# A change to a kernel

A Trainium2 kernel in raw Bass. Each change is traced through the code before it is run; then its result is given, and at the end why.

## The inputs

From the reference program:

~~~python
D_MODEL = 1024
BATCH = 1
SEQ = 512
DEPTH = 2
N_MIXERS = 2
N_RWKV_LAYERS = (DEPTH + N_MIXERS - 1) // N_MIXERS
N_DIFF_LAYERS = DEPTH // N_MIXERS
NORM_EPS = 1e-6
RW_HEAD = 64
RW_HEADS = D_MODEL // RW_HEAD
RW_WIDTH = RW_HEADS * RW_HEAD
RW_N_PROJ = 4
RW_N_MIX = 6
DECAY_LORA = max(32, int(round(1.8 * D_MODEL ** 0.5 / 32)) * 32)
ICLR_LORA = max(32, int(round(1.8 * D_MODEL ** 0.5 / 32)) * 32)
GN_EPS = 64e-5
DA_HEADS = 8
DA_QK_DIM = D_MODEL // DA_HEADS // 2
DA_V_DIM = 2 * DA_QK_DIM
DA_WIDTH = DA_HEADS * DA_V_DIM
DA_SUBLN_EPS = 1e-5
ROPE_THETA = 10000.0
Q_BLOCK = 128
PLE_DIM = 256
N_A_LAYERS = DEPTH // 2
N_B_LAYERS = DEPTH - N_A_LAYERS
CONV_WIDTH = 3
N_HEADS = 8
HEAD_DIM = 64
ATT_WIDTH = N_HEADS * HEAD_DIM
RMS_EPS = 1e-6
_drawn_inputs = setup_inputs
def setup_inputs(seed=0):
    out = dict(first_inputs(seed))
    for name, value in second_inputs(seed + 1).items():
        if name != "x":
            out[name + "_2"] = value
    return out
def setup_inputs(seed=0):
    import zlib
    import numpy as np
    out = dict(_drawn_inputs(seed))
    spreads = {}
    factors = {'rw_w1': 8.0,
     'rw_w2': 8.0,
     'rw_ln_b': 4.214,
     'da_lq1': 5.644,
     'da_lk1': 8.0,
     'da_lq2': 4.533,
     'da_lk2': 7.668,
     'pe_norm': 3.185,
     'norm_kv_2': 8.0,
     'norm_b_2': 7.831,
     'norm_f_2': 2.868}
    for name, (base, spread) in spreads.items():
        noise = np.random.default_rng([zlib.crc32(name.encode()), seed]).standard_normal(out[name].shape)
        drawn = base * np.exp(spread * noise) if base else spread * noise
        out[name] = __import__('jax').numpy.asarray(drawn.astype(out[name].dtype))
    for name, factor in factors.items():
        out[name] = (out[name] * factor).astype(out[name].dtype)
    return out
~~~

## The kernel

This version passes the check below. Parts that the changes do not touch are left out, as marked.

~~~python
import math
from contextlib import ExitStack
import numpy as np
import concourse.bass as bass
from concourse import mybir
P = 128
F32 = mybir.dt.float32
F32R = mybir.dt.float32r
ALU = mybir.AluOpType
ACT = mybir.ActivationFunctionType
AX = mybir.AxisListType
TOK = 512
DM = 1024
NT = DM // P
# ... lines 15 to 28 left out
(G_RW, MU_R, MU_K, MU_V, MU_G, MU_W, MU_A, W0, A0, K_K, K_A, R_K, LN_W, LN_B, G_DA,
# ... lines 30 to 41 left out
def constant_tables():
# ... lines 43 to 76 left out
    keep = np.ones((P, TOK), np.float32)
    keep[:, ::CH] = 0.0
    return {"consts": consts, "spread_heads": spread_heads, "spread_rows": spread_rows,
            "rope_table": np.ascontiguousarray(rope), "keep": keep}
RUN_PLE = ((0, 0), (34, 40))
RUN_K, RUN_R, RUN_V, RUN_GATE = (2, 8), (10, 16), (18, 24), (26, 32)
RUN_RWO, RUN_PE0 = (36, 48), (44, 56)
RUN_DA, RUN_DG = (52, 64), (76, 88)
RUN_DAO, RUN_PE1 = (84, 96), (92, 104)
RUN_CC, RUN_CX, RUN_CB, RUN_CG = (100, 112), (108, 120), (116, 128), (124, 136)
RUN_CO, RUN_SB, RUN_BO = (132, 144), (140, 152), (156, 168)
# ... lines 88 to 92 left out
A_K, A_R, A_V, A_GATE, A_RWO, A_PE0, A_DA, A_DAO, A_PE1, A_CONV, A_CO, A_KV, A_QG, A_BO = range(0, 14 * NT, NT)
# ... lines 94 to 98 left out
class Clock:
    def __init__(self, eng, sem):
        self.eng, self.sem, self.n, self.trip = eng, sem, 0, None
# ... lines 102 to 107 left out
    def step(self, ins):
        ins.then_inc(self.sem, 1)
        self.n += 1
        self.eng.wait_ge(self.sem, self.n if self.trip is None else self.trip * self.per + self.n)
# ... lines 112 to 120 left out
def row(buf, j):
    return buf[:, j, :] if isinstance(j, int) else buf[:, bass.ds(j, 1), :]
def emit(nc, ctx, a, out):
    base = (nc.sbuf_base + 31) // 32 * 32
    at = [0]
# ... lines 126 to 129 left out
    def resident(name, shape, dtype=F32):
        t = place(name, shape, dtype, at[0])
        at[0] += (int(np.prod(shape[1:])) * 4 + 31) // 32 * 32
        return t
    CST = resident("consts", [P, CONST_W])
    PRM = resident("params", [P, 256])
    STAT_KA = PRM[:, 216:216 + NT]
    NST = PRM[:, 224:224 + 2 * TT]
    G_TWO = PRM[:, 240:240 + NT]
# ... lines 139 to 143 left out
    a_at = at[0]
    AHI = resident("a_hi", [P, NT, TOK], F32R)
    ALO = resident("a_lo", [P, NT, TOK], F32R)
    x_at = at[0]
    XT = resident("x_t", [P, NT, TOK])
    RB = resident("rstd", [P, TOK])
    SQ = resident("squares", [P, 2, TOK])
    ACC = resident("sum_squares", [P, TOK])
    arena = at[0]
# ... lines 153 to 223 left out
    PS = ctx.enter_context(nc.psum_tensor("banks", [P, 8, TOK], F32))
    BANK = [PS[:, n, :] for n in range(8)]
    made = {}
    def sem(name):
        if name not in made:
            made[name] = ctx.enter_context(nc.semaphore(name))
        return made[name]
# ... lines 231 to 262 left out
    def prm(g, j=0):
        c = g * NT + j
        return PRM[:, c:c + 1] if isinstance(c, int) else PRM[:, bass.ds(c, 1)]
# ... lines 266 to 281 left out
    def _(sp):
# ... lines 283 to 316 left out
        sp.dma_start(KEEP[:, :], a["keep"]).then_inc(sem("tables_in"), 16)
# ... lines 318 to 337 left out
        sp.dma_start(D_XT.rearrange("j p t -> p j t"), XT[:, :, :]).then_inc(sem("x_spilled"), 16)
# ... lines 339 to 409 left out
        sp.dma_start(XT[:, :, :], D_XT.rearrange("j p t -> p j t")).then_inc(sem("x_spilled"), 16)
# ... lines 411 to 418 left out
        weights(a["pe_w_gate"][0], RUN_PE0[0], 1)
        sp.wait_ge(sem("act_ready"), A_RWO + NT)
# ... lines 421 to 425 left out
        weights(a["pe_w_gate"][0], RUN_PE0[0] + 4, 1, DM // 2)
# ... lines 427 to 434 left out
        weights(a["pe_w_gate"][1], RUN_PE1[0], 1)
        sp.wait_ge(sem("act_ready"), A_DAO + NT)
        sp.dma_start(PP[:, :, :], D_PLE[1].rearrange("j p t -> p j t")).then_inc(sem("pp_in"), 16)
        weights(a["pe_w_gate"][1], RUN_PE1[0] + 4, 1, DM // 2)
        win = a["w_in_a_2"][0]
        weights(win, RUN_CC[0], 2, 1 * DM)
# ... lines 441 to 459 left out
    def _(pool):
# ... lines 461 to 474 left out
        low, up = slice(0, CH), slice(CH, P)
        def place_kt(c):
            if c:
                pool.wait_ge(sem("w_mm"), c)
            for h, hp in enumerate((low, up)):
                pool.tensor_copy(XA[hp, :, h, :], KRX[hp, 0, :, chunk(c)]).then_inc(sem("kt_placed"), 1)
                pool.wait_ge(sem("kt_placed"), 2 * c + h + 1)
        def place_v(dst, n):
            for h, hp in enumerate((up, low)):
# ... lines 484 to 498 left out
        def scale_state(c):
            pool.wait_ge(sem("state_done"), 2 * c)
            for h, hp in enumerate((low, up)):
# ... lines 502 to 530 left out
    def _(pe):
        def split_product(dst, g_slot, block_at, k_act, first, last, buf=0):
            hi, lo = block_at(WHI[:, g_slot]), block_at(WLO[:, g_slot])
            a_hi, a_lo = ACTS[buf]
# ... lines 535 to 612 left out
        def rw_slot(s, middle=None):
            run, j = divmod(s, NT)
# ... lines 615 to 617 left out
            for k in range(NT):
                if j == 0:
                    pe.wait_ge(sem("act_ready"), A_K + NT * run + k + 1)
# ... lines 621 to 623 left out
                if k == 3 and middle is not None:
                    middle()
            last.then_inc(sem("mm_done"), 1)
        low, up = slice(0, CH), slice(CH, P)
        def lora_in(k):
            for n, (mix, rows_) in enumerate(((MIXW, low), (MIXA, up))):
# ... lines 630 to 632 left out
        def lora_out(j):
# ... lines 634 to 637 left out
            for n, rows_ in enumerate((low, up)):
# ... lines 639 to 672 left out
        def block_a(j):
# ... lines 674 to 676 left out
            for m in range(TT):
                o = slice(m * CH, (m + 1) * CH)
                for q, rows_ in enumerate((low, up)):
                    for h, hp in enumerate((low, up)):
# ... lines 681 to 740 left out
        def products(c, g):
# ... lines 742 to 745 left out
            for m4 in range(4):
                j, o = 4 * g + m4, slice(m4 * P, (m4 + 1) * P)
                kr = [KRX[hp, :, j, chunk(c)] for hp in (low, up)]
                for rows_, even, odd in ((low, 0, 1), (up, 1, 0)):
                    pe.matmul(xb[0][rows_, o], NKX[low, even, j, chunk(c)], kr[0], start=True, stop=True, skip_group_check=True)
# ... lines 751 to 758 left out
        def w_of(c):
# ... lines 760 to 764 left out
            for j in range(NT):
                for h, hp in enumerate((low, up)):
# ... lines 767 to 793 left out
        def u_of(c):
            pe.wait_ge(sem("corner_kept"), 4 * (c // 2) + 4)
            pe.wait_ge(sem("w_kept"), 2 * c + 2)
            for j in range(NT):
                for h, hp in enumerate((low, up)):
# ... lines 799 to 801 left out
        def s_of(c):
# ... lines 803 to 805 left out
            for j in range(NT):
                for h, hp in enumerate((low, up)):
# ... lines 808 to 810 left out
        def y_at(h, j):
            return YB[h][(low, up)[(h + j) % 2]][:, tile_cols(j)]
        def y_state(c):
# ... lines 814 to 818 left out
            for j in range(NT):
                for h, hp in enumerate((low, up)):
# ... lines 821 to 885 left out
        for n in range(2, 5):
            second_embedding(n)
        pe.wait_ge(sem("gn_rstd"), 2)
        def root_spread(j):
            head_spread(BANK[4 + j % 4], SPREADHR2, RKC2, j).then_inc(sem("gn_bcast"), 1)
        def bonus_add(j):
            pe.wait_ge(sem("gn_scaled"), j + 1)
            pe.matmul(BANK[4 + j % 4], IDENT, BVT[:, j, :], start=False, stop=True, skip_group_check=True
                      ).then_inc(sem("gn_bcast"), 1)
        for j in range(4):
            root_spread(j)
        second_embedding(5)
        second_embedding(6)
        bonus_add(2)
        second_embedding(7)
        def after_wait(k):
            if k < 4:
                root_spread(4 + k)
        def after_step(k):
            if k + 3 < NT:
                bonus_add(k + 3)
        def whole_slot(run, j, a0, buf, middle=None, ahead=None, behind=None):
            g, n = run[0] + j, run[1] + j
            low_ready(pe, g + 1)
            if run == RUN_DAO and j < 3:
                pe.wait_ge(sem("bank_free"), RUN_DAO[1] - (1 if j == 0 else 0))
            else:
                pe.wait_ge(sem("bank_free"), n - 3)
            if run == RUN_RWO and j < 4:
                pe.wait_ge(sem("ple_kept"), NT + (1, 5, 6, 4)[j])
            for k in range(NT):
                if j == 0:
                    pe.wait_ge(sem("act_ready"), a0 + k + 1)
                if ahead is not None:
                    ahead(k)
                last = split_product(BANK[j % 4], g % 2, lambda w, k=k: w[:, k, :], k, k == 0, k == NT - 1, buf)
                if behind is not None:
                    behind(k)
                if k == 2 and middle is not None:
                    middle()
# ... lines 926 to 934 stand in the diff
        g0, n0 = RUN_DA
        sums, spread = norm_rows(16, 6)
        def da_dense(first, last):
            for at in range(first, last):
                i, k = divmod(at, NT)
                if at == NT:
                    sums()
                if at == NT + 3:
                    spread()
                if k == 0:
                    low_ready(pe, g0 + i + 1)
                    pe.wait_ge(sem("bank_free"), n0 + i - (3 if i < 3 else 2))
                if i == 0:
                    pe.wait_ge(sem("act_ready"), A_DA + k + 1)
                m = split_product(BANK[i % 3], i % 2, lambda w, k=k: w[:, k, :], k, k == 0, k == NT - 1)
                if k == NT - 1:
                    m.then_inc(sem("mm_done"), 1)
        def scores(s):
            j, q = divmod(s, TT)
            if s == 0:
                pe.wait_ge(sem("rstd_kept"), 2)
                pe.wait_ge(sem("bank_free"), n0)
            else:
                pe.wait_ge(sem("exp_done"), 2 * s)
            pe.wait_ge(sem("rope_done"), 2 * j + 2)
            w = (q + 1) * P
            for comp in range(2):
                cp = slice(comp * CH, (comp + 1) * CH)
                m = pe.matmul(PS[:, 3 + comp, 0:w], DQT[cp, j, q * P:(q + 1) * P], DKT[cp, j, 0:w], start=True, stop=True)
            m.then_inc(sem("score_mm"), 1)
        def turn_v(j):
            pe.wait_ge(sem("v_staged"), j + 1)
            if j:
                pe.wait_ge(sem("att_turned"), 4 * j - 1)
            turn_four(BANK[5], [VSTAGE[:, j % 2, t * P:(t + 1) * P] for t in range(TT)]).then_inc(sem("v_mm"), 1)
        def turns(s):
            j, q = divmod(s, TT)
            pe.wait_ge(sem("att_done"), s + 1)
            if s >= 2:
                pe.wait_ge(sem("att_turned"), s - 1)
            pe.wait_ge(sem("v_turned"), j + 1)
            for t in range(q + 1):
                m = pe.transpose(BANK[5 + s % 2][:, t * P:(t + 1) * P], ATT[:, s % 2, t * P:(t + 1) * P], IDENT)
            m.then_inc(sem("turn_mm"), 1)
        def values(s):
            j, q = divmod(s, TT)
            pe.wait_ge(sem("att_turned"), s + 1)
            if q == 0 and j:
                pe.wait_ge(sem("head_out"), j)
            for t in range(q + 1):
                m = pe.matmul(BANK[7][:, q * P:(q + 1) * P], DV[:, t, j * P:(j + 1) * P], ATTT[:, s % 2, t * P:(t + 1) * P],
# ... lines 986 to 1029 left out
        run_of(RUN_PE1, A_PE1, 0, norm=norm_rows(24, 8))
        run_of(RUN_CC, A_CONV, 1, 4 * NT, norm=norm_rows(32, 11, True))
# ... lines 1032 to 1034 left out
        def sb_dense(first, last):
            for at in range(first, min(last, len(SB_SLOTS) * NT)):
                i, k = divmod(at, NT)
                if at == NT:
                    sums()
                if at == NT + 3:
# ... lines 1041 to 1047 left out
                if i < 2:
                    pe.wait_ge(sem("act_ready"), (A_KV, A_QG)[i] + k + 1)
# ... lines 1050 to 1093 left out
        for tick in range(SB_TICKS):
            at = 6 * tick
# ... lines 1096 to 1101 left out
            sb_dense(at, at + 2)
# ... lines 1103 to 1106 left out
            sb_dense(at + 2, at + 4)
            if 6 <= tick < SB_STEPS + 6:
                turn_weights(tick - 6, 1)
            sb_dense(at + 4, at + 6)
        g0, n0 = RUN_BO
        pe.wait_ge(sem("bank_free"), n0)
# ... lines 1113 to 1120 left out
        for u in range(4):
            low_ready(pe, g0 + u + 1)
            for m2 in range(2):
                j = 2 * u + m2
                if j >= 4:
                    pe.wait_ge(sem("bank_free"), n0 + j - 3)
                for k in range(HT4):
                    if j == 0:
                        pe.wait_ge(sem("act_ready"), A_BO + k + 1)
# ... lines 1130 to 1140 left out
        pe.wait_ge(sem("bank_free"), n0 + 5)
# ... lines 1142 to 1144 left out
    def _(act):
        def hi(g, trip=0):
# ... lines 1147 to 1149 left out
            act.activation(WHI[:, g % 2], WRAW[:, g % 4], ACT.Copy).then_inc(sem("hi_done"), 1)
        def keep_tile(j):
            act.wait_ge(sem("x_turned"), j + 1)
            act.activation(XT[:, j, :], BANK[j % 6], ACT.Copy).then_inc(sem("xt_kept"), 1)
# ... lines 1154 to 1162 left out
        def keep_rstd(dst, n, src):
            act.wait_ge(sem("norm_spread"), n)
            act.activation(dst, src, ACT.Copy).then_inc(sem("rstd_kept"), 1)
        for g, name in ((G_RW, "rw_norm"), (W0, "rw_w0"), (A0, "rw_a0"), (K_K, "rw_k_k"), (K_A, "rw_k_a"),
                        (LN_W, "rw_ln_w"), (LN_B, "rw_ln_b"), (G_DA, "da_norm")):
# ... lines 1168 to 1172 left out
        own = Clock(act, sem("act_chain"))
# ... lines 1174 to 1180 left out
        def keep_ple(n):
# ... lines 1182 to 1184 left out
            act.activation(PLEOUT[:, n % 4, :], BANK[n % 4], ACT.Copy).then_inc(sem("ple_kept"), 1)
        def split_mix(run, k, src):
            n = run * NT + k
            if run:
                if k < NT - 1:
                    act.wait_ge(sem("a_free"), (run - 1) * (NT - 1) + k + 1)
                else:
                    act.wait_ge(sem("mm_done"), RUN_K[1] + run * NT)
            act.wait_ge(sem("mix_done"), n + 1)
            act.activation(AHI[:, k, :], src, ACT.Copy).then_inc(sem("hi_act"), 1)
# ... lines 1195 to 1198 left out
        def split_p(t):
            act.wait_ge(sem("rows_turned"), t + 2)
            dst = AHI2[:, 4 + t, :] if t < 2 else P1S[:, 0, t - 2, :]
            act.activation(dst, BANK[2 + t], ACT.Copy).then_inc(sem("p_hi"), 1)
        def own_key(k):
# ... lines 1204 to 1207 left out
            else:
                act.wait_ge(sem("act_ready"), A_K + k - 2)
# ... lines 1210 to 1231 left out
        def keep_k(j):
            act.wait_ge(sem("mm_done"), RUN_K[1] + j + 1)
            act.activation(KRX[:, 0, j, :], BANK[j % 4], ACT.Copy)
            if j >= 4:
                act.wait_ge(sem("kk_mm"), 1)
            act.activation(TMP[:, j % 4, :], BANK[j % 4], ACT.Square, scale=prm(K_K, j)).then_inc(sem("kk_squared"), 1)
        def sigmoids(j):
# ... lines 1239 to 1241 left out
            act.activation(SIG[:, j % 2, :], BANK[4], ACT.Sigmoid, bias=prm(W0, j)).then_inc(sem("sig_done"), 1)
            act.activation(NKX[:, 0, j, :], BANK[5], ACT.Sigmoid, bias=prm(A0, j)).then_inc(sem("sig_done"), 1)
        for j in range(NT):
# ... lines 1245 to 1253 left out
            if j == 0:
                act.wait_ge(sem("tables_in"), 64)
                act.activation(SPREADHR[:, :, :], SPREADH[:, :, :], ACT.Copy)
            if j >= 4:
                if j == 4:
                    act.wait_ge(sem("lora_mm"), NT)
                    act.activation(LT[0:CH, :], BANK[6][0:CH, :], ACT.Tanh).then_inc(sem("lora_act"), 1)
                    act.activation(LT[CH:P, :], BANK[6][CH:P, :], ACT.Copy).then_inc(sem("lora_act"), 1)
# ... lines 1262 to 1290 left out
        def k_factor(j):
            if j:
                act.wait_ge(sem("el_done"), j)
            act.activation(RB[:, :], NKX[:, 0, j, :], ACT.Identity, bias=STAT_KA[:, j:j + 1], scale=prm(K_A, j)
                           ).then_inc(sem("k_factor"), 1)
        def keep_a(j):
# ... lines 1297 to 1299 left out
            act.activation(SQ[:, j % 2, :].rearrange("p (h e) -> p h e", h=2), PS[:, 4:6, 0:TT * CH], ACT.Copy
# ... lines 1301 to 1317 left out
        def keep_v(j):
# ... lines 1319 to 1325 left out
            act.activation(TMP[:, j % 2, :], BANK[j % 4], ACT.Copy).then_inc(sem("v_kept"), 1)
        low, up = slice(0, CH), slice(CH, P)
        def stack_v(j):
# ... lines 1329 to 1331 left out
            for q, rows_ in enumerate((low, up)):
                for h, dst in enumerate((up, low)):
                    act.activation(to[dst, q], src[rows_, :, h, :], ACT.Copy).then_inc(sem("v_stacked"), 1)
# ... lines 1335 to 1375 left out
        def keep(dst, src, done):
            act.activation(dst, src, ACT.Copy).then_inc(sem(done), 1)
        def keep_rows(c, g):
# ... lines 1379 to 1384 left out
            keep(dst[:, :, 0, :], src[:, :, 0, :], "rows_kept")
            keep(dst[low, :, 1, :], src[up, :, 1, :], "rows_kept")
            keep(dst[up, :, 1, :], src[low, :, 1, :], "rows_kept")
        def keep_first_corner(pair, h):
            act.wait_ge(sem("corner_mm"), 2 * pair + 1)
            keep(TRT[block_rows(h, 1)].rearrange("p n j t -> p (n j t)"), BANK[4 - h][block_rows(h, 1)], "corner_kept")
        def keep_second_corner(pair, h):
            act.wait_ge(sem("corner_mm"), 2 * pair + 2)
            dst = TRI0[block_rows(h, 0)] if pair == 0 else TRI1[block_rows(h, 0), 2 * pair - 2:2 * pair]
            keep(dst[:, :, :, BL:CH], BANK[4 - h][block_rows(h, 0)].rearrange("p (n j t) -> p n j t", j=NT, t=BL), "corner_kept")
        def keep_y(c):
            act.wait_ge(sem("yx_mm"), c + 1)
            for h, done in enumerate(("y_even", "y_odd")):
                for par in range(2):
                    src = BANK[6 + h][(low, up)[(h + par) % 2]].rearrange("p (j e t) -> p e j t", e=2, t=CH)
                    keep(YT[(low, up)[h], par::2, c * CH:(c + 1) * CH], src[:, par], done)
# ... lines 1401 to 1403 left out
        for c in range(NC):
            act.wait_ge(sem("w_mm"), c + 1)
            keep(WX[low], BANK[3][low], "w_kept")
            if c == 0:
                keep_second_corner(0, 0)
            else:
                keep_y(c - 1)
            act.wait_ge(sem("u_mm"), c + 1)
            if c == 0:
                act.wait_ge(sem("v_placed"), 4)
            keep(UV[low, :, 0, :], BANK[4][low], "u_kept")
            pair = (c + 1) // 2 if c % 2 and c + 1 < NC else 0
            if c + 2 < NC:
                keep_rows(c + 1, 0)
            if pair:
                for h in range(2):
                    keep_first_corner(pair, h)
            if c + 2 < NC:
                keep_rows(c + 1, 1)
            if pair:
                for h in range(2):
                    keep_second_corner(pair, h)
            if c in (4, 6):
                hi(RUN_PLE[1][0] + (c - 4) // 2)
        keep_y(NC - 1)
        for j in range(NT):
            act.wait_ge(sem("gn_center"), j + 1)
            act.activation(GSQ[:, j, :], gn_bank(j), ACT.Square).then_inc(sem("gn_squared"), 1)
        act.wait_ge(sem("gn_in"), 32)
        act.activation(SPREADHR2[:, :, :], SPREADH2[:, :, :], ACT.Copy)
        act.wait_ge(sem("gn_mm"), 2)
        own.step(act.activation(RK2[:, :], BANK[6], ACT.Ln, bias=eps(1), scale=1.0 / CH))
        own.step(act.activation(RK2[:, :], RK2[:, :], ACT.Exp, scale=-0.5))
        act.activation(RKS2[:, :], RK2[:, :], ACT.Identity, scale=SIGN).then_inc(sem("gn_rstd"), 1)
        def split(buf, k, src, scale=None):
            if scale is None:
                m = act.activation(ACTS[buf][0][:, k, :], src, ACT.Copy)
            else:
                m = act.activation(ACTS[buf][0][:, k, :], src, ACT.Identity, scale=scale)
            m.then_inc(sem("hi_act"), 1)
        def square_tile(n, src):
            if n >= 2:
                act.wait_ge(sem("acc_done"), n - 1)
            act.activation(BANK[5 + n % 2], src, ACT.Square).then_inc(sem("sq_done"), 1)
        def embed(run, load, n0, buf, gain):
            for j in range(NT):
                act.wait_ge(sem("gate_scaled"), NT * load + j + 1)
                act.activation(BANK[j % 4], BANK[j % 4], ACT.Sigmoid).then_inc(sem("ple_gate"), 1)
# ... lines 1452 to 1459 stand in the diff
            if n >= 4:
                act.wait_ge(sem(f"ple_out{n % 4}"), 48)
            act.activation(P1OUT[:, n % 4, :], BANK[SECOND_BANKS[n]], ACT.Copy).then_inc(sem("ple_kept"), 1)
        keep_second(2)
        keep_second(3)
        hi(RUN_RWO[0])
        keep_second(4)
        for k in range(NT):
            if k < 2:
                act.wait_ge(sem("gn_done"), k + 1)
            else:
                act.wait_ge(sem("gn_bcast"), (5, 7, 9, 11, 13, 14)[k - 2])
            split(0, k, BANK[4 + k % 4])
            if k < 3:
                keep_second(5 + k)
            if k == 4:
                hi(RUN_RWO[0] + 1)
        act.preload_act_table_set("sqrt_and_others")
        for j in range(NT):
            if j:
                hi(RUN_RWO[0] + j + 1)
            act.wait_ge(sem("bank_free"), RUN_RWO[1] + j + 1)
            split(1, j, XT[:, j, :], prm(G_PE0, j))
            square_tile(j, XT[:, j, :])
        hi(RUN_PE0[0] + 1)
        rows_root(2, TT)
        hi(RUN_PE0[0] + 2)
        keep_rstd(RB[:, :], 2, BANK[4])
        embed(RUN_PE0, 0, 8, 0, lambda j: prm(G_DA, j))
        act.preload_act_table_set("sqrt_and_others")
        rows_root(3, TT)
        hi(RUN_DA[0] + 2)
        g0, n0 = RUN_DA
        def rotate(n):
            j, which = divmod(n, 2)
            act.wait_ge(sem("mm_done"), n0 + 3 * j + which + 1)
            if n >= 2:
                act.wait_ge(sem("rope_done"), n)
            for q in range(2 if n == 1 else 4):
                m = act.activation(rotated_tile(n)[32 * (q ^ 1):32 * (q ^ 1) + 32, :],
                                   BANK[(3 * j + which) % 3][32 * q:32 * q + 32, :], ACT.Copy)
            m.then_inc(sem("rotated"), 1)
        rotate(0)
        keep_rstd(RB[:, :], 3, BANK[4])
        act.wait_ge(sem("da_in"), 96)
        act.activation(SPREADR[:, :, :], SPREAD[:, :, :], ACT.Copy)
        act.wait_ge(sem("lambda_sums"), 2)
        act.activation(STAT[:, 2, 2:4], STAT[:, 2, 0:2], ACT.Exp).then_inc(sem("lambda_sums"), 1)
        def keep_v(j):
            act.wait_ge(sem("v_mm"), j + 1)
            act.activation(DV[:, :, j * P:(j + 1) * P], BANK[5].rearrange("p (t d) -> p t d", t=TT), ACT.Copy
                           ).then_inc(sem("v_turned"), 1)
        def exps(s):
            w = (s % TT + 1) * P
            act.wait_ge(sem("neg_max"), s + 1)
            for comp in range(2):
                act.activation(ES[:, s % 2, comp, 0:w], PS[:, 3 + comp, 0:w], ACT.Exp,
                               bias=STAT[:, s % 2, 2 + comp:3 + comp], scale=QK_SCALE,
                               accum_out=STAT[:, s % 2, 4 + comp:5 + comp]).then_inc(sem("exp_done"), 1)
        def keep_att(s):
            w = (s % TT + 1) * P
            act.wait_ge(sem("turn_mm"), s + 1)
            if s >= 2:
                act.wait_ge(sem("value_mm"), s - 1)
            act.activation(ATTT[:, s % 2, 0:w], BANK[5 + s % 2][:, 0:w], ACT.Copy).then_inc(sem("att_turned"), 1)
        for tick in range(DA_STEPS + 4):
            p, q = divmod(tick, 4)
            if q == 0 and p:
                hi(g0 + 3 * p + 1)
            if tick >= 4:
                exps(tick - 4)
# ... lines 1531 to 1547 left out
            act.activation(DGT[:, j, :], DGT[:, j, :], ACT.Silu).then_inc(sem("dg_done"), 1)
        def split_sub(k):
            act.wait_ge(sem("sub_done"), k + 1)
            split(1, k, DQT[:, k, :])
        hi(g0 + 28)
        keep_att(DA_STEPS - 1)
        for j in range(4):
            sub_square(j)
        for j in range(3):
            d_gate(j)
        hi(g0 + 29)
        for j in range(4, NT):
            sub_square(j)
        d_gate(3)
        hi(g0 + 30)
        act.wait_ge(sem("sub_mm"), 2)
        act.activation(RK8[:, :], BANK[3], ACT.Sqrt, bias=eps(2), scale=1.0 / P).then_inc(sem("sub_rstd"), 1)
        d_gate(4)
        act.wait_ge(sem("sub_rstd"), 2)
        act.activation(RK8H[:, :], RK8[:, :], ACT.Copy).then_inc(sem("sub_rstd"), 1)
        hi(g0 + 31)
        d_gate(5)
        hi(g0 + 32)
        for k in range(4):
            split_sub(k)
        d_gate(6)
        for k in range(4, 6):
            split_sub(k)
        d_gate(7)
        hi(g0 + 33)
        for k in range(6, NT):
            split_sub(k)
        act.preload_act_table_set("sqrt_and_others")
        for j in range(NT):
            if j:
                hi(RUN_DAO[0] + j + 1)
            act.wait_ge(sem("bank_free"), RUN_DAO[1] + j + 1)
            split(0, j, XT[:, j, :], prm(G_PE1, j))
            square_tile(16 + j, XT[:, j, :])
        hi(RUN_PE1[0] + 1)
        rows_root(4, TT)
        hi(RUN_PE1[0] + 2)
        keep_rstd(RB[:, :], 4, BANK[4])
        embed(RUN_PE1, 1, 24, 1, lambda j: G_TWO[:, j:j + 1])
        act.preload_act_table_set("sqrt_and_others")
        rows_root(5, 2 * TT)
        keep_rstd(RB2[:, :], 5, BANK[7])
        keep_rstd(RB[:, :], 6, BANK[4])
        for u in range(3 * NT):
            hi(RUN_CC[0] + u + 2)
        for j in range(NT):
            hi(RUN_CG[0] + j + 2)
            act.wait_ge(sem("gate_scaled"), 2 * NT + j + 1)
            act.activation(BANK[j % 4], BANK[j % 4], ACT.Silu).then_inc(sem("cg_done"), 1)
            act.wait_ge(sem("conv_done"), j + 1)
            split(0, j, CV[:, j, :])
        act.preload_act_table_set("sqrt_and_others")
        for j in range(NT):
            hi(RUN_CO[0] + j + 2)
            act.wait_ge(sem("bank_free"), RUN_CO[1] + j + 1)
            split(1, j, XT[:, j, :], prm(G_KV, j))
            square_tile(32 + j, XT[:, j, :])
        g0, n0 = RUN_SB
        def split_qg(k):
            split(0, k, XT[:, k, :], prm(G_B, k))
        for k in range(6):
            split_qg(k)
        hi(g0 + 2)
        for k in range(6, NT):
            split_qg(k)
        rows_root(6, TT)
        keep_rstd(RB[:, :], 7, BANK[4])
        act.preload_act_table_set("natural_log_exp_and_others")
        def weights_of(s):
            w = (sb_step(s)[1] + 1) * P
            act.wait_ge(sem("z_free"), s + 1)
            if s >= 2:
                act.wait_ge(sem("wturn_mm"), 2 * s - 2)
            act.activation(SATT[:, s % 2, :, 0:w], SSUF[:, s % 2, :, 0:w], ACT.Exp).then_inc(sem("weights_done"), 1)
        def keep_weights(s):
            w = (sb_step(s)[1] + 1) * P
            act.wait_ge(sem("wturn_mm"), 2 * s + 1)
            act.activation(SATTT[:, s % 2, 0, 0:w], BANK[6][:, 0:w], ACT.Copy).then_inc(sem("weights_turned"), 1)
        def keep_sv(j):
            act.wait_ge(sem("sv_mm"), j + 1)
            act.activation(SV[:, :, j * P:(j + 1) * P], BANK[6].rearrange("p (t d) -> p t d", t=TT), ACT.Copy
                           ).then_inc(sem("sv_turned"), 1)
        def gate_of(j):
            act.wait_ge(sem("bank_free"), n0 + 12 + j + 1)
            act.activation(SGT[:, j, :], SGT[:, j, :], ACT.Silu).then_inc(sem("sg_done"), 1)
        def split_pair(k):
            act.wait_ge(sem("pair_gated"), k + 1)
            split(1, k, SQT[:, k, :])
# ... lines 1641 to 1678 left out
        n0 = RUN_BO[1]
        for j in range(NT):
            act.wait_ge(sem("bank_free"), n0 + j + 1)
# ... lines 1682 to 1685 left out
            act.activation(SQ[:, j % 2, :], XT[:, j, :], ACT.Square).then_inc(sem("sq_done"), 1)
            if j >= 4:
                act.wait_ge(sem("final_mm"), j - 3)
            act.activation(FT[:, j % 4, :], XT[:, j, :], ACT.Identity, scale=prm(G_LAST, j)).then_inc(sem("final_scaled"), 1)
            if j == 2:
                hi(RUN_BO[0] + 3)
            if j == 5:
                act.wait_ge(sem("final_mm"), 4)
                for t in range(TT):
                    act.activation(OROWS[:, t, 0:TOK], BANK[4 + t], ACT.Copy).then_inc(sem("rows_out"), 1)
# ... lines 1696 to 1699 left out
        for t in range(TT):
            act.activation(OROWS[:, t, TOK:DM], BANK[4 + t], ACT.Copy, scale=NST[:, t:t + 1]).then_inc(sem("rows_out"), 1)
    @block.vector
    def _(dve):
        own = Clock(dve, sem("dve_chain"))
# ... lines 1705 to 1707 left out
        def keep_tile(j):
            dve.wait_ge(sem("x_turned"), j + 1)
            dve.tensor_copy(XT[:, j, :], BANK[j]).then_inc(sem("xt_done"), 1)
# ... lines 1711 to 1728 left out
        def mixed(dst, mu, k):
            return stt(out=dst, in0=DX[:, k, :], scalar=prm(mu, k), in1=H[:, k, 1:TOK + 1], op0=ALU.mult, op1=ALU.add)
        def lo_mix(run, k, src):
            dve.wait_ge(sem("hi_act"), A_K + run * NT + k + 1)
            tt(ALO[:, k, :], src, AHI[:, k, :].bitcast(F32), ALU.subtract).then_inc(sem("act_ready"), 1)
        def normalized(j):
            dve.wait_ge(sem("xt_kept" if j in ACT_TILES else "xt_done"), (ACT_TILES if j in ACT_TILES else DVE_TILES).index(j) + 1)
            stt(out=H[:, j, 1:TOK + 1], in0=XT[:, j, :], scalar=prm(G_RW, j), in1=BANK[7], op0=ALU.mult, op1=ALU.mult
                ).then_inc(sem("h_done"), 1)
        def shifted_part(dst, mu, k, parts):
            dve.wait_ge(sem("own_part"), parts)
            return stt(out=dst, in0=H[:, k, 0:TOK], scalar=prm(mu, k), in1=dst, op0=ALU.mult, op1=ALU.add)
# ... lines 1741 to 1795 left out
        def elements(j):
# ... lines 1797 to 1799 left out
            stt(out=T1, in0=K_, scalar=prm(K_K, j), in1=BANK[6], op0=ALU.mult, op1=ALU.mult
# ... lines 1801 to 1815 left out
        def bonus_mul(j):
            dve.wait_ge(sem("r_kept"), j + 1)
            dve.wait_ge(sem("el_done"), j + 1)
            stt(out=bonus_product(j), in0=KRX[:, 1, j, :], scalar=prm(R_K, j), in1=NKX[:, 1, j, :], op0=ALU.mult, op1=ALU.mult
# ... lines 1820 to 1903 left out
        low, up = slice(0, CH), slice(CH, P)
# ... lines 1905 to 1908 left out
        def keep_strict(c, g):
            dve.wait_ge(sem("x_mm"), 2 * c + g + 1)
            for h, other in enumerate((up, low)):
# ... lines 1912 to 1918 left out
        def next_state(c):
            dve.wait_ge(sem("s_mm"), c + 1)
            for h, hp in enumerate((low, up)):
# ... lines 1922 to 1928 left out
        def keep(dst, src, done):
            dve.tensor_copy(dst, src).then_inc(sem(done), 1)
# ... lines 1931 to 1933 left out
        keep(TRT[block_rows(1, 1)].rearrange("p n j t -> p (n j t)"), BANK[3][block_rows(1, 1)], "corner_kept")
        for g in range(2):
            keep_incl(0, g)
        for c in range(NC):
            dve.wait_ge(sem("w_mm"), c + 1)
            keep(WX[up], tiles(BANK[4][up]), "w_kept")
            if c == 0:
                dve.wait_ge(sem("corner_mm"), 2)
                keep(TRI0[block_rows(1, 0), :, :, BL:CH],
# ... lines 1943 to 1949 left out
            keep(UV[up, :, 1, :], tiles(BANK[3][up]), "u_kept")
# ... lines 1951 to 1957 left out
        def gated_bonus(j):
            own.step(stt(out=BVT[:, j, :], in0=BVT[:, j, :], scalar=prm(LN_B, j), in1=GT[:, j, :], op0=ALU.add, op1=ALU.mult))
        for j in range(NT):
            dve.wait_ge(sem("gn_squared"), j + 1)
            stt(out=YT[:, j, :], in0=gn_bank(j), scalar=prm(LN_W, j), in1=GT[:, j, :], op0=ALU.mult, op1=ALU.mult
# ... lines 1963 to 1965 left out
            tt(BANK[4 + j % 4], YT[:, j, :], BANK[4 + j % 4], ALU.mult).then_inc(sem("gn_scaled"), 1)
        def gn_add(j):
            dve.wait_ge(sem("gn_scaled"), j + 1)
            tt(BANK[4 + j % 4], BANK[4 + j % 4], BVT[:, j, :], ALU.add).then_inc(sem("gn_done"), 1)
        dve.wait_ge(sem("gn_in"), 32)
        for j in range(4):
            gated_bonus(j)
        dve.wait_ge(sem("gn_rstd"), 1)
        stt(out=RKC2[:, :], in0=RK2[:, :], scalar=IS_LOW, in1=RKS2[:, :].bitcast(F32), op0=ALU.mult, op1=ALU.add
            ).then_inc(sem("gn_rstd"), 1)
        def split_lo(a0, buf, k, src, scale=None):
            dve.wait_ge(sem("hi_act"), a0 + k + 1)
            a_hi, a_lo = ACTS[buf]
            if scale is None:
                m = tt(a_lo[:, k, :], src, a_hi[:, k, :].bitcast(F32), ALU.subtract)
            else:
                m = stt(out=a_lo[:, k, :], in0=src, scalar=scale, in1=a_hi[:, k, :].bitcast(F32),
                        op0=ALU.mult, op1=ALU.subtract)
            m.then_inc(sem("act_ready"), 1)
        def residual_tile(run, j):
            got(run[1] + j)
            tt(XT[:, j, :], XT[:, j, :], BANK[j % 4], ALU.add).then_inc(sem("bank_free"), 1)
        def sum_square(n, first):
            dve.wait_ge(sem("sq_done"), n + 1)
            if first:
                m = dve.tensor_copy(ACC[:, :], BANK[5 + n % 2])
            else:
                dve.wait_ge(sem("acc_done"), n)
                m = tt(ACC[:, :], ACC[:, :], BANK[5 + n % 2], ALU.add)
            m.then_inc(sem("acc_done"), 1)
        def sum_both(j):
            n = 24 + j
            dve.wait_ge(sem("sq_done"), n + 1)
            sq = BANK[5 + n % 2]
            if j == 0:
                dve.tensor_copy(ACC[:, :], sq)
                ts(ACC2[:, :], sq, G_SQ[:, 0:1], None, ALU.mult).then_inc(sem("acc_done"), 1)
            else:
                dve.wait_ge(sem("acc_done"), n)
# ... lines 2005 to 2022 stand in the diff
        gn_add(0)
        gn_add(1)
        for k in range(NT):
            if k + 2 < NT:
                gn_scale(k + 2)
            if k + 5 < NT:
                gated_bonus(k + 5)
            split_lo(A_RWO, 0, k, BANK[4 + k % 4])
        dve.wait_ge(sem("x_spilled"), 32)
        for n in range(4):
            dve.wait_ge(sem(f"ple_out{n}"), 64)
        for j in range(NT):
            residual_tile(RUN_RWO, j)
            split_lo(A_PE0, 1, j, XT[:, j, :], prm(G_PE0, j))
# ... lines 2037 to 2048 stand in the diff
            own.step(tt(LQ[:, 2 * n, :], LQ[:, 2 * n, :], LQ[:, 2 * n + 1, :], ALU.mult))
            dve.tensor_reduce(LAM[:, n:n + 1], LQ[:, 2 * n, :], AX.X, ALU.add).then_inc(sem("lambda_sums"), 1)
        rows_rstd(5, TT)
        dve.wait_ge(sem("rstd_kept"), 2)
        for n in range(2):
            own.step(tt(ROPE[:, n, :], ROPE[:, n, :], RB[:, :], ALU.mult))
        n0 = RUN_DA[1]
        def rope(n):
            j, which = divmod(n, 2)
            if n == 1:
                got(n0 + 1)
                dve.wait_ge(sem("rope_done"), 1)
                for q in (2, 3):
                    own.step(dve.tensor_copy(rotated_tile(1)[32 * (q ^ 1):32 * (q ^ 1) + 32, :], BANK[1][32 * q:32 * q + 32, :]))
                dve.wait_ge(sem("rotated"), 2)
                tt(RTMP[:, 1, :], BANK[1], ROPE[:, 0, :], ALU.mult).then_inc(sem("bank_free"), 1)
                own.step(tt(RTMP[:, 2, :], rotated_tile(1), ROPE[:, 1, :], ALU.mult))
                tt(DKT[:, 0, :], RTMP[:, 1, :], RTMP[:, 2, :], ALU.add).then_inc(sem("rope_done"), 1)
                return
            dve.wait_ge(sem("rotated"), n + 1)
            tt(RTMP[:, 1, :], BANK[(3 * j + which) % 3], ROPE[:, 0, :], ALU.mult).then_inc(sem("bank_free"), 1)
            own.step(tt(RTMP[:, 2, :], RTMP[:, 0, :], ROPE[:, 1, :], ALU.mult))
            tt((DQT, DKT)[which][:, j, :], RTMP[:, 1, :], RTMP[:, 2, :], ALU.add).then_inc(sem("rope_done"), 1)
        for n in range(2):
            rope(n)
        dve.wait_ge(sem("lambda_sums"), 3)
        own.step(tt(LAM[:, 4:5], LAM[:, 3:4], LAM[:, 2:3], ALU.subtract))
        own.step(ts(LAM[:, 7:8], LAM[:, 4:5], -LAMBDA_INIT, None, ALU.add))
        own.step(dve.memset(LAM[:, 6:7], 1.0))
        def stage_v(j):
            got(n0 + 3 * j + 2)
            if j >= 2:
                dve.wait_ge(sem("v_mm"), j - 1)
            tt(VSTAGE[:, j % 2, :], BANK[(3 * j + 2) % 3], RB[:, :], ALU.mult).then_inc(sem("v_staged"), 1)
            dve.wait_ge(sem("v_staged"), j + 1)
            dve.sem_inc(sem("bank_free"), 1)
        def raw_gate(j):
            i = 3 * NT + j
            got(n0 + i)
# ... lines 2088 to 2140 left out
        def lo_sub(k):
            split_lo(A_DAO, 1, k, DQT[:, k, :])
        own.step(ts(SUBG, PRM[:, SUBLN * NT:SUBLN * NT + 1], 1.0 - LAMBDA_INIT, None, ALU.mult))
        raw_gate(2)
        gate_first(0)
        gate_first(1)
        raw_gate(3)
        head_out(NT - 1)
        gate_first(2)
        raw_gate(4)
        gate_first(3)
        dve.wait_ge(sem("sub_rstd"), 1)
        dve.reciprocal(RK8[:, :], RK8[:, :]).then_inc(sem("sub_rstd"), 1)
        gate_first(4)
        dve.wait_ge(sem("sub_rstd"), 3)
        tt(RK8L[:, :], RK8[:, :], RK8H[:, :].bitcast(F32), ALU.subtract).then_inc(sem("sub_rstd"), 1)
        raw_gate(5)
        for j in range(4):
            scale_last(j)
        gate_first(5)
        raw_gate(6)
        for k in range(3):
            lo_sub(k)
        for j in range(4, 6):
            scale_last(j)
        for j in range(6, NT):
            scale_first(j)
        lo_sub(3)
        gate_last(6)
        raw_gate(7)
        lo_sub(4)
        gate_last(7)
        for k in range(5, NT):
            lo_sub(k)
        g_first, g_conv = (PRM[:, g * NT:(g + 1) * NT] for g in (G_FIRST, G_CONV))
        own.step(tt(G_SQ, g_first, g_first, ALU.mult))
        own.step(tt(G_TWO, g_first, g_conv, ALU.mult))
        for j in range(NT):
            residual_tile(RUN_DAO, j)
            split_lo(A_PE1, 0, j, XT[:, j, :], prm(G_PE1, j))
# ... lines 2181 to 2192 stand in the diff
        stt(out=NST[:, TT:2 * TT], in0=BANK[7][:, 0:TT], scalar=1.0 / DM, in1=NST[:, TT:2 * TT], op0=ALU.mult, op1=ALU.add
            ).then_inc(sem("norm_stat"), 1)
        rows_rstd(10, 2 * TT)
        own.step(dve.memset(CU[:, :, 0:2], 0.0))
        dve.wait_ge(sem("rstd_kept"), 4)
        for j in range(NT):
            got(RUN_CC[1] + j)
            tt(CU[:, j, 2:TOK + 2], BANK[j % 4], RB2[:, :], ALU.mult).then_inc(sem("bank_free"), 1)
            if j == 0:
                dve.wait_ge(sem("rstd_kept"), 5)
            own.step(stt(out=XT[:, j, :], in0=XT[:, j, :], scalar=prm(G_FIRST, j), in1=RB[:, :], op0=ALU.mult, op1=ALU.mult))
        for j in range(NT):
            b, y = BANK[j % 4], CV[:, j, :]
            def tap(n, j=j):
                return CU[:, j, n:n + TOK]
            got(RUN_CX[1] + j)
            dve.wait_ge(sem("bank_free"), RUN_CC[1] + j + 1)
            own.step(tt(b, b, RB2[:, :], ALU.mult))
            tt(tap(2), tap(2), b, ALU.mult).then_inc(sem("bank_free"), 1)
            dve.wait_ge(sem("bank_free"), RUN_CX[1] + j + 1)
            own.step(ts(y, tap(2), prm(CONV2, j), None, ALU.mult))
            own.step(stt(out=y, in0=tap(1), scalar=prm(CONV1, j), in1=y, op0=ALU.mult, op1=ALU.add))
            own.step(stt(out=y, in0=tap(0), scalar=prm(CONV0, j), in1=y, op0=ALU.mult, op1=ALU.add))
        for j in range(NT):
            b, y = BANK[j % 4], CV[:, j, :]
            got(RUN_CB[1] + j)
            own.step(tt(b, b, RB2[:, :], ALU.mult))
            tt(y, y, b, ALU.mult).then_inc(sem("bank_free"), 1)
        for j in range(NT):
            b, y = BANK[j % 4], CV[:, j, :]
            got(RUN_CG[1] + j)
            tt(b, b, RB2[:, :], ALU.mult).then_inc(sem("gate_scaled"), 1)
            if j:
                split_lo(A_CO, 0, j - 1, CV[:, j - 1, :])
            dve.wait_ge(sem("cg_done"), j + 1)
            dve.wait_ge(sem("bank_free"), RUN_CB[1] + j + 1)
            tt(y, y, b, ALU.mult).then_inc(sem("conv_done"), 1)
            dve.wait_ge(sem("conv_done"), j + 1)
            dve.sem_inc(sem("bank_free"), 1)
        split_lo(A_CO, 0, NT - 1, CV[:, NT - 1, :])
        for j in range(NT):
            residual_tile(RUN_CO, j)
            split_lo(A_KV, 1, j, XT[:, j, :], prm(G_KV, j))
            sum_square(32 + j, j == 0)
        n0 = RUN_SB[1]
        def lo_qg(k):
            split_lo(A_QG, 0, k, XT[:, k, :], prm(G_B, k))
        def keep_slot(i):
            kind, j = SB_SLOTS[i]
            got(n0 + i)
# ... lines 2243 to 2351 left out
~~~

## The check

Each version is built for the chip and then run in the instruction-level simulator with its race detector on. The run must end, and the outputs must be finite and agree with the reference within bounds. A version can fail by a data race, a semaphore race, a deadlock, NaN or inf, wrong values, a read of memory that it has not written, or a refusal by the build. The simulator fills memory that was never written with NaN and refuses most reads of bytes that still belong to an earlier tile.

## Change 1, to the kernel above

~~~diff
--- before.py
+++ after.py
@@ -926,9 +926,9 @@
             last.then_inc(sem("mm_done"), 1)
         def run_of(run, a0, buf, tiles=NT, norm=None, first=0):
             for j in range(first, tiles):
-                if norm is not None and j == 1:
-                    norm[0]()
-                whole_slot(run, j, a0, buf, norm[1] if norm is not None and j == 1 else None)
+                if norm is not None and j == 2:
+                    norm[1]()
+                whole_slot(run, j, a0, buf, norm[0] if norm is not None and j == 1 else None)
         whole_slot(RUN_RWO, 0, A_RWO, 0, None, after_wait, after_step)
         run_of(RUN_RWO, A_RWO, 0, first=1)
         run_of(RUN_PE0, A_PE0, 1, norm=norm_rows(8, 4))
@@ -1452,8 +1452,8 @@
                 if j:
                     hi(run[0] + j + 2)
                 act.wait_ge(sem("embedded"), NT * load + j + 1)
+                split(buf, j, BANK[j % 4], gain(j))
                 own.step(act.activation(XT[:, j, :], BANK[j % 4], ACT.Copy))
-                split(buf, j, XT[:, j, :], gain(j))
                 square_tile(n0 + j, XT[:, j, :])
         def keep_second(n):
             act.wait_ge(sem("mm_done"), RUN_PLE[1][1] + n + 1)
@@ -2005,18 +2005,21 @@
                 tt(ACC[:, :], ACC[:, :], sq, ALU.add)
                 stt(out=ACC2[:, :], in0=sq, scalar=G_SQ[:, j:j + 1], in1=ACC2[:, :], op0=ALU.mult, op1=ALU.add
                     ).then_inc(sem("acc_done"), 1)
-        def embed(run, load, finish):
+        def embed(run, load, low, squares):
             dve.wait_ge(sem("pp_in"), 16 * (load + 1))
             for j in range(NT):
                 b = BANK[j % 4]
                 got(run[1] + j)
                 tt(b, b, RB[:, :], ALU.mult).then_inc(sem("gate_scaled"), 1)
                 if j:
-                    finish(j - 1)
+                    low(j - 1)
                 dve.wait_ge(sem("ple_gate"), NT * load + j + 1)
                 own.step(tt(b, b, PP[:, j, :], ALU.mult))
                 tt(b, b, XT[:, j, :], ALU.add).then_inc(sem("embedded"), 1)
-            finish(NT - 1)
+                if j:
+                    squares(j - 1)
+            low(NT - 1)
+            squares(NT - 1)
         gated_bonus(4)
         gn_scale(0)
         gn_scale(1)
@@ -2037,12 +2040,13 @@
             sum_square(j, j == 0)
         rows_rstd(3, TT)
         dve.wait_ge(sem("rstd_kept"), 1)
-        def finish_first(j):
+        def low_first(j):
             split_lo(A_DA, 0, j, BANK[j % 4], prm(G_DA, j))
+        def squares_first(j):
             sum_square(8 + j, j == 0)
             dve.wait_ge(sem("acc_done"), 8 + j + 1)
             dve.sem_inc(sem("bank_free"), 1)
-        embed(RUN_PE0, 0, finish_first)
+        embed(RUN_PE0, 0, low_first, squares_first)
         dve.wait_ge(sem("da_in"), 96)
         LAM = STAT[:, 2, :]
         for n in range(2):
@@ -2181,12 +2185,13 @@
             sum_square(16 + j, j == 0)
         rows_rstd(7, TT)
         dve.wait_ge(sem("rstd_kept"), 3)
-        def finish_second(j):
+        def low_second(j):
             split_lo(A_CONV, 1, j, BANK[j % 4], G_TWO[:, j:j + 1])
+        def squares_second(j):
             sum_both(j)
             dve.wait_ge(sem("acc_done"), 24 + j + 1)
             dve.sem_inc(sem("bank_free"), 1)
-        embed(RUN_PE1, 1, finish_second)
+        embed(RUN_PE1, 1, low_second, squares_second)
         dve.wait_ge(sem("norm_mm"), 5)
         own.step(ts(NST[:, 0:TT], BANK[4][:, 0:TT], 1.0 / DM, NORM_EPS, ALU.mult, ALU.add))
         own.step(ts(NST[:, TT:2 * TT], NST[:, 0:TT], NORM_EPS, None, ALU.mult))
~~~

### Trace

1. Hunks in order.
 - PE `run_of`: for runs given a `norm` (RUN_PE0, RUN_PE1 and RUN_CC), `norm[0]` moves from before slot 1 to the middle of slot 1 (after k == 2). `norm[1]` moves from the middle of slot 1 to before slot 2.
 - ACT `embed`: `split(buf, j, BANK[j % 4], gain(j))` now precedes the XT copy and reads PSUM instead of XT[:, j]. It touches AHI/AHI2 through ACTS[buf], `hi_act`, banks 0-3 and XT.
 - DVE `embed`: `finish` becomes `low` and `squares`. `low(j-1)` keeps its place; `squares(j-1)` moves behind the `embedded` increment of trip j.
 - `finish_first` and `finish_second` are split into low_ and squares_ halves, with the same bodies and the same bank_free increments. The two calls follow.

2. PE order. `norm_rows` is left out, but `sums, spread = norm_rows(16, 6)` names the pair, so norm[0] is sums and norm[1] is spread. Sums still precede spread. Could the later spread starve slot 2? For RUN_CC, slot 2 has g = 102, and `hi(102)` stands on ACT behind `rows_root(5, 2 * TT)` and the two `keep_rstd` calls on BANK[7] and BANK[4], which need the spread. PE issues spread before slot 2's `low_ready(pe, g + 1)`, so the needed instruction comes first.
 Slot 1 needs hi(101), which ACT's embed for RUN_PE1 issues at j = 7 (92 + 9), ahead of rows_root. In RUN_PE0, hi(45) precedes rows_root(2). No cycle arises here.

3. Does sums in the middle of slot 1 spoil the open group in BANK[1]? The norm results are read from BANK[4] and BANK[7] (`keep_rstd(RB[:, :], 2, BANK[4])`). The Trainium skill's PSUM page limits a first matmul's clearing of written-bits to its own bank and quadrants, so bank 1 keeps its partial sum. The run's slots use banks 0-3 only.

4. DVE `embed`, semaphore progress. Trip 0: got(n0), scale, wait ple_gate, multiply, embedded = 1. Trip 1: scale bank 1, low(0), wait ple_gate 2, embedded 2, squares(0), bank_free n0+1.
 Slot 4 waits bank_free `n - 3` = n0+1, which trip 1 supplies before DVE needs got(n0+4) in trip 4. In the middle, trip 4's squares(3) gives n0+4, which slot 7 needs, and DVE asks for slot 7 only in trip 7. After the loop, low(7) and squares(7) give the eighth increment.

5. ACT against that order. square_tile(n0+j) waits acc_done n0+j-1, which is the sum of tile j-2, done in DVE trip j-1. Could ACT block there while DVE waits for ACT? In trip j DVE waits ple_gate j+1, and ACT's sigmoid j sits behind square j-1, which needs the sum of tile j-3 from trip j-2. That trip is already past. low(j-1) needs split j-1, behind square j-2, needing sum j-4. Also past, so the handshake advances.

6. Bank reuse. Does bank_free still cover ACT's XT copy? squares(j) waits sq_done for tile j. ACT's square follows `own.step(...)`, whose completion wait covers the copy. DVE's low(j) is earlier in its own order, and the wait on acc_done precedes `dve.sem_inc`. The PE overwrite of bank j % 4 is therefore behind the copy, and the release remains sound.

7. Values and new operand. XT is a Copy of the same fp32 bank, and `split` applies `ACT.Identity, scale=scale` to it, so the high part equals the old one. Low already took BANK[j % 4] as source. ACT reading PSUM is legal, and the AHI output is unchanged. DVE's stt has one tensor from PSUM and a_hi in SBUF, also legal.

8. What does `hi_act` now promise? Old order: XT copy finished through own.step, then split from XT, then hi_act. When DVE's low(j) passed `dve.wait_ge(sem("hi_act"), a0 + k + 1)`, ACT had no read of BANK[j % 4] left. New order: split reads the bank and increments hi_act, and the next ACT instruction is `own.step(act.activation(XT[:, j, :], BANK[j % 4], ACT.Copy))`, again reading that bank, with no wait before it.

9. Is DVE's read ordered against that copy by anything? low(j) is `stt(... in0=BANK[j % 4] ...)`, guarded by hi_act alone. The copy's own increment goes to ACT's `act_chain`, which DVE's low does not wait on; sq_done is waited on only in squares(j), after low(j).
 First trip: in trip 1 DVE scales bank 1, then runs low(0) once hi_act = a0+1, while ACT copies bank 0 to XT[:, 0]. Middle, j = 4: low(3) on bank 3 opens on split 3 as ACT copies bank 3. Last: after embedded 8, DVE runs squares(6), then low(7) on bank 3 when split 7 completes, exactly when the copy of bank 3 starts. Both cover 128 partitions × 512 columns, hence every quadrant.

10. Do two reads matter? The Trainium skill's PSUM page says any two different engines on one bank and quadrant at once raise PSUM_COLLISION, ScalarE reads against VectorE reads included, and colliding readers mostly get wrong data. So read against read is a conflict here, and it occurs in both embeds.

11. Do printed neighbours show the same care? In `rope(1)` DVE copies quadrants 2 and 3 of BANK[1] while ACT's rotate(1) takes quadrants 0 and 1, and DVE waits `rotated` 2 before reading the whole bank. `gn_squared` likewise puts ACT's read of gn_bank before DVE's. Neither overlaps reads in one quadrant, so they supply no counterexample.

12. Other races. XT[:, j] is read by DVE before embedded j and written by ACT after it. AHI is written after the same waits as before. ACC and banks 5/6 keep their sq_done/acc_done pairing.

13. Weighing: progress, values and bank release hold. The fault is the unordered pair of reads of BANK[j % 4], ACT's XT copy against DVE's low part, first reachable at tile 0 of RUN_PE0. The forecast is a PSUM bank conflict reported as a data race. The remaining doubt is whether the detector counts two reads.

Verdict before the run: it fails with a data race (chance of passing: 20 in 100).

### Result

The version failed with a data race.

~~~text
PsumBankConflict: PSUM bank conflict (core 0): DVE READ(banks) and the earlier Activation READ(banks) both use PSUM bank 0, partitions 0-31, and nothing orders them: the earlier instruction is Activation instruction #416 and engine DVE is only synchronized with Activation instructions through #415.
Prior Instruction I-8985 : ACT Activation out=[dt.float32@b_x_t_56_set:[[4096, 128], [1, 512]]] in=[dt.float32@banks_set:[[4096, 128], [1, 512]], 0, 1, 0] func=ActivationFunctionType.Copy  update:S[act_chain]++1
Current Instruction I-11097 : DVE TensorScalarPtr wait:S[hi_act]>=49 out=[dt.float32r@b_a_lo_55_set:[[4096, 128], [1, 512]]] in=[dt.float32@banks_set:[[4096, 128], [1, 512]], dt.float32@b_params_50_set+112:[[256, 128], [1, 1]], dt.float32@b_a_hi_54_set:[[4096, 128], [1, 512]]] op0=AluOpType.mult reverse0=False op1=AluOpType.subtract reverse1=False apply_transpose=False is_tensor_scalar_addr=False is_scalar_tensor_tensor=True is_tensor_tensor_scan=False negate_second_output=False  update:S[act_ready]++1
~~~

## Trying a fix

Steps 8 to 10 found it: Activation #416 (I-8985) is the XT copy, and I-11097 is `low_first(0)` with `S[hi_act]>=49`, on bank 0. Both low halves need a wait that follows the copy. The square's `sq_done` supplies it without restoring the old `split` order.

~~~diff
--- before.py
+++ after.py
@@ -2042,4 +2042,5 @@
         dve.wait_ge(sem("rstd_kept"), 1)
         def low_first(j):
+            dve.wait_ge(sem("sq_done"), 8 + j + 1)
             split_lo(A_DA, 0, j, BANK[j % 4], prm(G_DA, j))
         def squares_first(j):
@@ -2187,4 +2188,5 @@
         dve.wait_ge(sem("rstd_kept"), 3)
         def low_second(j):
+            dve.wait_ge(sem("sq_done"), 24 + j + 1)
             split_lo(A_CONV, 1, j, BANK[j % 4], G_TWO[:, j:j + 1])
         def squares_second(j):
~~~

The square of tile j is issued behind the copy's own completion wait, so counts 9 + j and 25 + j order both ACT bank reads before the low part. Square j needs the sum of tile j-2, which DVE finishes in trip j-1, while `low(j)` stands in trip j+1; no cycle follows. The remaining risk is a hidden fault in the moved `norm` calls, whose bodies are left out. Chance of passing: 88 in 100.

The patched version passed the check.

The run confirms that the two `sq_done` waits close the reported conflict, though the patched version was not run on a chip; the wait in `low_second` was not tested alone. The patch orders more than needed: the low part had to be ordered against the copy, but it now waits for the square too, which reads `XT[:, j, :]` and writes `BANK[5 + n % 2]`, not the shared bank. "Both low halves need a wait" is too strict: making the copy of tile j wait for the `act_ready` count of that tile's low part would, by reading the code, also serve. "`low(j)` stands in trip j+1" fails for `low(7)`, which follows the loop.

## Why change 1 failed

The rule is the PSUM skill page's: accesses by two engines to one bank and quadrant need an order, reads included. In the passing kernel the XT copy came first, completed under `own.step`, and split read XT, so `hi_act` covered ACT's last read of the bank.

A chip is exposed too: colliding reads mostly return wrong data. Whether the two reads would overlap in time there was not measured.

The trace in hindsight. Steps 8 and 9 decided it, and both hold. The result settles step 13's doubt: the detector does count two reads. Step 2 inferred the roles in `norm_rows` from the `sums, spread` unpacking, and step 3 the norm banks from `keep_rstd`; the defining lines are left out. Step 12's "after the same waits as before" is not exact: the write of AHI no longer stands behind the XT copy's own completion wait. No fault came of that, since `split` no longer reads XT there. The moved norm calls bore no part in the fault, and the patched version keeps them and passes. The same pair in RUN_PE1, covered by step 10's "both embeds", follows from the shared ACT code but is not shown by the message.

To carry over. When an engine's semaphore-carrying read of a PSUM bank is moved ahead of another read of that bank in the same quadrant, check that the waiter on the other engine is still ordered against the later read, even if both only read.
